# A change to a kernel

A Trainium2 kernel in raw Bass. Each change is traced through the code before it is run; then its result is given, and at the end why.

## The inputs

From the reference program:

~~~python
D_MODEL = 1024
BATCH = 1
SEQ = 1024
DEPTH = 2
DEC_BATCH = 8
DEC_SEQ = 16
PAST_LEN = 512
CHUNK = 64
N_MIXERS = 2
N_A = (DEPTH + 1) // 2
N_B = DEPTH // 2
A_HEADS = 16
A_KV_HEADS = 4
A_HEAD_DIM = D_MODEL // A_HEADS
A_GROUP = A_HEADS // A_KV_HEADS
IDX_HEADS = 8
IDX_DIM = 64
TOPK_MAX = 256
Q_BLOCK = 128
A_SPLITS = [A_HEADS * A_HEAD_DIM, A_KV_HEADS * A_HEAD_DIM, A_KV_HEADS * A_HEAD_DIM,
            IDX_HEADS * IDX_DIM, IDX_DIM, IDX_HEADS]
A_IN = sum(A_SPLITS)
GLA_HEADS = 4
GLA_DK = D_MODEL // 2 // GLA_HEADS
GLA_DV = D_MODEL // GLA_HEADS
GLA_RANK = 16
GLA_TAU = 16.0
GLA_CHUNK = 64
B_SPLITS = [GLA_HEADS * GLA_DK, GLA_HEADS * GLA_DK, GLA_HEADS * GLA_DV, D_MODEL, GLA_RANK]
B_IN = sum(B_SPLITS)
D_FF = 4 * D_MODEL
EPS = 1e-6
kernel_name = 'dsa_gla_streaming_encoder_step'
_drawn_inputs = setup_inputs
def setup_inputs(seed: int = 0) -> dict:
    key = jax.random.key(seed)
    ks = jax.random.split(key, 20)
    f32 = jnp.float32
    nrm = lambda k, shp, s: jax.random.normal(k, shp, f32) * s
    return {
        'x_prompt': nrm(ks[0], (BATCH, SEQ, D_MODEL), 1.0),
        'x_sample': nrm(ks[1], (DEC_BATCH, DEC_SEQ, D_MODEL), 1.0),
        'cache_k': nrm(ks[2], (N_A, DEC_BATCH, PAST_LEN, A_KV_HEADS, A_HEAD_DIM), 1.0),
        'cache_v': nrm(ks[3], (N_A, DEC_BATCH, PAST_LEN, A_KV_HEADS, A_HEAD_DIM), 1.0),
        'cache_kidx': nrm(ks[4], (N_A, DEC_BATCH, PAST_LEN, IDX_DIM), 1.0),
        'state_gla': nrm(ks[5], (N_B, DEC_BATCH, GLA_HEADS, GLA_DK, GLA_DV), 1.0),
        'norm_mix': 1.0 + nrm(ks[6], (DEPTH, D_MODEL), 0.01),
        'norm_ffn': 1.0 + nrm(ks[7], (DEPTH, D_MODEL), 0.01),
        'norm_final': 1.0 + nrm(ks[8], (D_MODEL,), 0.01),
        'a_w_in': nrm(ks[9], (N_A, D_MODEL, A_IN), D_MODEL ** -0.5),
        'a_w_o': nrm(ks[10], (N_A, A_HEADS * A_HEAD_DIM, D_MODEL), (A_HEADS * A_HEAD_DIM) ** -0.5),
        'b_w_in': nrm(ks[11], (N_B, D_MODEL, B_IN), D_MODEL ** -0.5),
        'b_w_a2': nrm(ks[12], (N_B, GLA_RANK, GLA_HEADS * GLA_DK), GLA_RANK ** -0.5),
        'b_b_a': nrm(ks[13], (N_B, GLA_HEADS * GLA_DK), 0.1),
        'b_norm': 1.0 + nrm(ks[14], (N_B, GLA_DV), 0.01),
        'b_w_o': nrm(ks[15], (N_B, GLA_HEADS * GLA_DV, D_MODEL), (GLA_HEADS * GLA_DV) ** -0.5),
        'ffn_w_up': nrm(ks[16], (DEPTH, D_MODEL, D_FF), D_MODEL ** -0.5),
        'ffn_w_down': nrm(ks[17], (DEPTH, D_FF, D_MODEL), D_FF ** -0.5),
    }
def setup_inputs(seed=0):
    import zlib
    import numpy as np
    out = dict(_drawn_inputs(seed))
    spreads = {}
    factors = {}
    for name, (base, spread) in spreads.items():
        noise = np.random.default_rng([zlib.crc32(name.encode()), seed]).standard_normal(out[name].shape)
        drawn = base * np.exp(spread * noise) if base else spread * noise
        out[name] = __import__('jax').numpy.asarray(drawn.astype(out[name].dtype))
    for name, factor in factors.items():
        out[name] = (out[name] * factor).astype(out[name].dtype)
    return out
~~~

## The kernel

This version passes the check below. Parts that the changes do not touch are left out, as marked.

~~~python
from contextlib import ExitStack
import numpy as np
import concourse.bass as bass
from concourse import mybir
F32 = mybir.dt.float32
F32R = mybir.dt.float32r
U32 = mybir.dt.uint32
BF16 = mybir.dt.bfloat16
F16 = mybir.dt.float16
ACT = mybir.ActivationFunctionType
ALU = mybir.AluOpType
AX = mybir.AxisListType
P = 128
D = 1024
KB = D // P
SEQ, DEC_B, DEC_T, PAST = 1024, 8, 16, 512
NT_P = SEQ // P
NT = NT_P + 1
TOK = NT * P
GRP = 3
NG = NT // GRP
GW = GRP * P
HEADS, KVH, HD = 16, 4, 64
IH, ID = 8, 64
# ... lines 25 to 27 left out
GH, DK, DV, RANK = 4, 128, 256, 16
# ... lines 29 to 31 left out
CW = 256
# ... lines 33 to 36 left out
NEG = -1.0e30
LEVELS = (64, 32, 16, 8, 4, 2, 1)
# ... lines 39 to 53 stand in the diff
    def ps(self, name, shape, dt=F32):
        return self.ctx.enter_context(self.nc.psum_tensor(f"{self.name}_{name}", shape, dt))
    def sem(self, name):
        self.sems.append(self.nc.alloc_semaphore(f"{self.name}_{name}"))
        return self.sems[-1]
class TwoSlots:
    def __init__(self, *slots):
        self.slots = slots
    def __getitem__(self, at):
        return self.slots[at[1]][(at[0],) + tuple(at[2:])]
class Shared:
    def __init__(self, nc, ctx, name, ident, weights=True, raw0=None):
        def sb(what, shape, dt=F32):
            return ctx.enter_context(nc.sbuf_tensor(f"{name}_{what}", shape, dt))
        self.ident, self.sb = ident, sb
        self.xhi, self.xlo = sb("xT_hi", [P, KB, TOK], F32R), sb("xT_lo", [P, KB, TOK], F32R)
        if raw0 is not None:
            self.raw0 = raw0
        if weights:
            self.add_weights(first_raw=raw0 is not None)
    def add_first_raw(self):
        self.raw0 = self.sb("w_raw0", [P, KB, CW])
    def add_weights(self, first_raw=False):
        sb = self.sb
        self.raw = TwoSlots(self.raw0, sb("w_raw1", [P, KB, CW])) if first_raw else sb("w_raw", [P, 2, KB, CW])
# ... lines 79 to 85 stand in the diff
        self.order = order if order is not None else range(NT)
# ... lines 87 to 93 stand in the diff
        else:
            self.stored = [b.sem(tag + "y_stored0"), b.sem(tag + "y_stored1")]
        if self.normed:
            self.junk = b.sb(tag + "sq_junk", [P, D])
            self.g = b.sb(tag + "gamma", [P, D])
            self.ss, self.ms, self.rstd = b.sb(tag + "sumsq", [P, NT]), b.sb(tag + "meansq", [P, NT]), b.sb(tag + "rstd", [P, NT])
            self.mhalf = b.sb(tag + "mhalf", [P, 1])
            self.u = b.sb(tag + "u", [P, 2, D])
            self.gamma_in, self.sumsq_ready = b.sem(tag + "gamma_in"), b.sem(tag + "sumsq_ready")
            self.mhalf_ready, self.ms_ready, self.rstd_ready = b.sem(tag + "mhalf_ready"), b.sem(tag + "ms_ready"), b.sem(tag + "rstd_ready")
            self.u_ready = b.sem(tag + "u_ready")
        self.t_done, self.hi_done, self.lo_done = b.sem(tag + "t_done"), b.sem(tag + "thi_done"), b.sem(tag + "tlo_done")
# ... lines 106 to 111 left out
    def wait_tile(self, e, t):
        if self.src_sb is None:
            if t >= self.there:
                e.wait_ge(self.tile_in[t % self.XS], 16 * (t // self.XS + 1 - (t % self.XS < self.there)))
        else:
            self.ready(e, t)
    def load_gamma(self, e):
        if self.normed:
            e.dma_start(self.g[:, :], bc(self.gamma, D)).then_inc(self.gamma_in, 16)
    def load(self, e, t):
        if t < self.there:
            return
        if t >= self.XS:
            if self.normed:
# ... lines 126 to 131 stand in the diff
            self.wait_tile(e, t)
# ... lines 133 to 136 left out
    def act_hi(self, e, t):
        for half in range(2):
            e.wait_ge(self.t_done, 2 * t + half + 1)
            e.activation(self.sh.xhi[:, 4 * half:4 * half + 4, self.cols(t)],
                         self.psT[:, (2 * t + half) % self.ring, :].rearrange("p (k c) -> p k c", k=4), ACT.Copy).then_inc(self.hi_done, 1)
# ... lines 142 to 187 left out
    def sp_store(self, e, t):
        e.wait_ge(self.u_ready, t + 1)
        e.dma_start(self.y(t), self.u[:, t % 2, :]).then_inc(self.stored[t % 2], 16)
    def sp_stored(self, e):
        e.wait_ge(self.stored[0], 16 * ((NT + 1) // 2))
        e.wait_ge(self.stored[1], 16 * (NT // 2))
    def wait_ready(self, e, tiles):
        e.wait_ge(self.lo_done, 2 * tiles)
# ... lines 196 to 202 stand in the diff
        self.pre = pre
# ... lines 204 to 223 stand in the diff
        self.units = units = []
        orders = orders or {}
        for ci, c in enumerate(chunks):
# ... lines 227 to 240 left out
        self.n_stores = []
# ... lines 242 to 247 left out
    def slot(self, ci):
        return (self.slot0 + ci) % 2
# ... lines 250 to 253 left out
    def splits(self, ci):
        return ci
# ... lines 256 to 305 left out
    def sp_store(self, sp, u):
        if u["stores"]:
            sp.wait_ge(self.unit_out, u["i"] + 1)
        for dst, view in u["stores"]:
            sp.dma_start(dst, view(self.stage[:, u["i"] % self.NB, :])).then_inc(self.stored[u["i"] % self.NB], 16)
# ... lines 311 to 313 left out
    def sp_chunks(self, sp):
        for ci in range(len(self.chunks)):
            self.sp_load_w(sp, ci + 2)
            for u in self.of[ci]:
                self.sp_store(sp, u)
# ... lines 319 to 325 stand in the diff
        i, NA = u["i"], self.NA
        if u is self.of[u["c"]][0] and u["c"] > 0:
            pe.wait_ge(self.wlo_done, self.splits(u["c"]))
        if i >= NA:
            pe.wait_ge(self.unit_out, i - NA + 1)
        s, last, n = self.slot(u["c"]), KB * len(TERMS) - 1, 0
        w, x = (self.sh.whi, self.sh.wlo), (self.sh.xhi, self.sh.xlo)
        for k in range(KB):
            if i == 0 and self.first and k % (KB // 2) == 0:
                pe.wait_ge(self.w0lo_done, k // (KB // 2) + 1)
# ... lines 336 to 344 left out
    def pe_narrow(self, pe, us):
        i0, NA = us[0]["i"], self.NA
        pe.wait_ge(self.wlo_done, self.splits(us[0]["c"]))
        if us[-1]["i"] >= NA:
            pe.wait_ge(self.unit_out, us[-1]["i"] - NA + 1)
        assert us[0]["c"] == len(self.chunks) - 1
        s, last, n = self.slot(us[0]["c"]), KB * 2 - 1, 0
        for k in range(KB):
            for x in (self.sh.xhi, self.sh.xlo):
                for u in us:
                    mm = pe.matmul(self.acc[u["p0"]:u["p0"] + u["m"], u["i"] % NA, 0:GW], self.sh.raw[:, s, k, 0:u["m"]],
                                   x[:, k, u["g"] * GW:(u["g"] + 1) * GW].bitcast(F32), start=(n == 0), stop=(n == last))
# ... lines 357 to 362 stand in the diff
            e.wait_ge(self.unit_done, i + 1 - self.pre)
        if i >= NB:
            e.wait_ge(self.unit_out, i - NB + 1)
        if u["stored_before"]:
            e.wait_ge(self.stored[i % NB], u["stored_before"])
    def act_evacuate(self, act, u):
# ... lines 369 to 371 left out
        act.activation(self.stage[0:m, s, 0:n], self.acc[0:m, u["i"] % self.NA, 0:n], ACT.Copy, scale=scale).then_inc(self.unit_out, 1)
# ... lines 373 to 378 left out
    def dve_evacuate(self, dve, u):
# ... lines 380 to 383 left out
        if u["op"] == "resid":
            cols = self.h[:, u["t"], u["c"] * CW:u["c"] * CW + n]
            if self.residual is not None:
                dve.wait_ge(self.res_in[s], 16 * (i // self.NB + 1))
                dve.tensor_tensor(cols, src, self.res[:, s, 0:n], ALU.add).then_inc(self.unit_out, 1)
            else:
                dve.tensor_tensor(cols, src, cols, ALU.add).then_inc(self.unit_out, 1)
        elif u["op"] == "silu":
            dve.wait_ge(self.sig_done, u["sig_before"] + 1)
            dve.tensor_tensor(self.stage[rows, s, 0:n], src, self.sig[rows, s, 0:n], ALU.mult).then_inc(self.unit_out, 1)
        elif u["op"] == "copy":
            dve.tensor_copy(self.stage[rows, s, 0:n], src).then_inc(self.unit_out, 1)
# ... lines 396 to 407 stand in the diff
                              gamma=next_gamma, banks=st.psT if st else None)
        spilled = b.sem("spilled") if spill else None
        NCH = len(chunks)
        head_units = gm.of[0] if st is not None else []
# ... lines 412 to 418 stand in the diff
                    st.load(sp, 0)
                    st.load_gamma(sp)
                if not preset:
# ... lines 422 to 484 left out
            def _(pe):
                if st:
                    st.pe_transpose(pe, 0)
                    for t in range(NT):
                        if t + 1 < NT:
                            st.pe_transpose(pe, t + 1)
                        st.wait_ready(pe, t + 1)
# ... lines 492 to 497 left out
                for u in tail_units:
                    gm.pe_unit(pe, u)
# ... lines 500 to 507 stand in the diff
                    for t in range(NT):
                        st.dve_norm(dve, t)
                        if t == 0 and not preset:
# ... lines 511 to 527 left out
                        tail.dve_lo(dve, u["t"] - 2)
                if tail:
# ... lines 530 to 536 stand in the diff
    DU = NT * (D // 512)
    with Block(nc, name) as b:
        up_raw, up_hi, up_lo = (z[:, 0, :, :] for z in (sh.raw, sh.whi, sh.wlo))
# ... lines 540 to 547 left out
        up_done, dn_done, added = b.sem("up_done"), b.sem("dn_done"), b.sem("added")
        relu_done, sq_done = b.sem("relu_done"), b.sem("sq_done")
        hid_hi_done, hid_lo_done = b.sem("hid_hi_done"), b.sem("hid_lo_done")
        next_done = b.sem("next_done")
        tail = TokenStage(b, sh, src_sb=h, gamma=next_gamma, y=y,
                          ready=lambda e, t: e.wait_ge(added, (NCH - 1) * DU + 2 * (t + 1)))
        def up_src(i):
            return w_up[:, bass.ds(i * CW, CW)].rearrange("(k p) n -> p k n", p=P)
        def dn_src(i):
            return w_down[bass.ds(i * CW, CW), :].rearrange("(k p) n -> p k n", p=P)
        def chunks_loop(e, body):
            body(0, True, False)
# ... lines 560 to 566 stand in the diff
                tail.load_gamma(sp)
                if y is not None:
# ... lines 569 to 572 left out
            def _(act):
                act.dma_start(up_raw, up_src(1)).then_inc(up_in, 16)
                def body(i, first, last):
                    act.wait_ge(dn_in, i * 16 + 16)
                    if not first:
                        act.wait_ge(dn_done, i * DU)
# ... lines 579 to 585 stand in the diff
                        act.wait_ge(relu_done, i * UU + (u + 1))
                        act.activation(hid_hi[:, j, g * GW:(g + 1) * GW], relu[:, u % 2, :], ACT.Square)\
# ... lines 588 to 625 left out
            def _(pe):
                w_up_s, w_dn_s = (up_hi, up_lo), (dn_hi, dn_lo)
                x_s, hid_s = (sh.xhi, sh.xlo), (hid_hi, hid_lo)
                def body(i, first, last):
                    if not first:
# ... lines 631 to 636 stand in the diff
                        for k in range(KB):
                            for a, c in TERMS:
                                mm = pe.matmul(up_acc[:, u % 3, 0:GW], w_up_s[a][:, k, j * P:(j + 1) * P],
# ... lines 640 to 642 left out
                        mm.then_inc(up_done, 1)
                    pe.wait_ge(dn_lo_done, i + 1)
                    for v in range(DU):
                        t, half = v // 2, v % 2
                        if v % (2 * GRP) == 0:
                            pe.wait_ge(hid_lo_done, i * UU + FB * (t // GRP + 1))
# ... lines 649 to 707 left out
CHOICE = [5, 7, 6, 4, 3, 2]
# ... lines 709 to 719 left out
    def __init__(self, b, score, done=None):
        self.score, self.top8 = score, b.sb("top8", [P, 8])
        self.top8_done, self.replaced, self.bias_done = b.sem("top8_done"), b.sem("replaced"), b.sem("bias_done")
        self.rounds = 0
        self.done = dict(done or {})
# ... lines 725 to 739 left out
    def __init__(self, b, score, y):
        self.score, self.y = score, y
        n = len(SEARCHED)
        self.f, self.zero = b.sb("probe", [P, n], U32), b.sb("zero", [P, n], U32)
        self.least, self.balance, self.accept = (b.sb(x, [P, n]) for x in ("least", "balance", "accept"))
        self.signs = b.sb("signs", [P, n, SEQ], BF16)
        self.begun, self.least_set = b.sem("begun"), b.sem("least_set")
        self.probed, self.balanced = b.sem("probed"), b.sem("balanced")
        self.judged, self.stepped, self.settled = b.sem("judged"), b.sem("stepped"), b.sem("settled")
# ... lines 749 to 785 left out
class Found:
    PARTS = 5
    def __init__(self, b, score, y):
        self.score, self.y = score, y
        self.sums, self.rank, self.mark = b.sb("found_sums", [P, SEQ]), b.sb("found_rank", [P, SEQ], F16), b.sb("found_mark", [P, SEQ], BF16)
        self.above, self.count, self.accept, self.need = (b.sb(f"found_{x}", [P, 1]) for x in ("above", "count", "accept", "need"))
        self.done, self.bias_done, self.n = b.sem("found_done"), b.sem("found_bias_done"), 0
# ... lines 793 to 798 left out
    def dve_part(self, dve, i, part):
# ... lines 800 to 823 left out
        else:
            self.step(dve.scalar_tensor_tensor(sc, sc, at, rank, ALU.is_lt, ALU.max))
# ... lines 826 to 839 stand in the diff
        q_in, q_split = b.sb("q_in", [P, 2, IH, P]), b.sb("q_split", [P, 2, IH, P], F32R)
# ... lines 841 to 843 left out
        slot = b.ps("slot", [P, 2, 2, 512])
# ... lines 845 to 858 left out
        q_loaded = [b.sem("q_loaded0"), b.sem("q_loaded1")]
# ... lines 860 to 866 stand in the diff
        steps = [[("s_new", 0, 0), ("s_turn", 0, 0)]]
        for x in range(DEC_B):
            steps.append([("s_turn", x + 1, 0)][:x + 1 < DEC_B] + [("s_dots", x, 0)])
# ... lines 870 to 944 left out
        for kind, x, ih in plan:
# ... lines 946 to 948 left out
                ring_no[kind, x, ih] = len(ring_no)
# ... lines 950 to 956 stand in the diff
                    t = CHOICE[x]
# ... lines 958 to 1023 left out
            def _(pool):
# ... lines 1025 to 1035 left out
                splits = 1
                for kind, t, ih in plan:
                    if kind == "index" and ih == IH - 1 and NUMBER[t] + 2 < len(CHOICE):
                        pool.wait_ge(gm.wlo_done, gm.splits(splits))
                        q_lo(NUMBER[t] + 2)
                        pool.wait_ge(q_lo_done, NUMBER[t] + 3)
                    elif kind == "unit" and t is gm.of[t["c"]][-1] and t["c"] + 2 < len(chunks):
                        splits = t["c"] + 2
# ... lines 1044 to 1050 stand in the diff
                    for c in range(4):
                        mm = pe.transpose(slot[:, r, 0, c * P:(c + 1) * P],
# ... lines 1053 to 1212 left out
                        ch.dve_round(dve, t)
# ... lines 1214 to 1220 stand in the diff
    PAIRS, PB, L_S = KVH // 2, PAST // P, PAST + DEC_T
    assert DEC_B * PAIRS == HEADS
    SR = 3
    N = NT * HEADS
# ... lines 1225 to 1240 left out
    key_bank, prep_bank, bank_of, banks = {}, {}, {}, 1
# ... lines 1242 to 1254 left out
    def outs(g):
        first = start_of[SAMPLE] // GH4
        return g + max(0, min(g - first, HEADS // GH4))
    STORES = lambda t: PAIRS * 2 * GH4 if t == SAMPLE else 1
# ... lines 1259 to 1261 left out
    late = [t for t in CHOICE if t in left]
# ... lines 1263 to 1272 left out
    with Block(nc, name) as b:
# ... lines 1274 to 1279 left out
        q_split = b.sb("q_split", [P, 2, HEADS, P], F32R)
        q_s, q_new = b.sb("q_streams", [P, PAIRS, DEC_B, P]), pre_q[:, 0:PAIRS * GH4 * P].rearrange("p (a g n) -> p a g n", a=PAIRS, g=GH4)
        PR = 2 * SR + 2
# ... lines 1283 to 1289 stand in the diff
        open_, none = b.sb("open", [P, T0, T0 * P]), b.sb("none", [P, L_S // 2])
        rows_of = b.sb("rows_of", [P, DEC_B, P], BF16)
        rows_done = b.sem("rows_done")
        LR = 4
# ... lines 1294 to 1300 stand in the diff
        k_loaded, v_loaded = b.sem("k_loaded"), b.sem("v_loaded")
# ... lines 1302 to 1307 left out
        qk_done, masked, exp_done = b.sem("qk_done"), b.sem("masked"), b.sem("exp_done")
# ... lines 1309 to 1320 stand in the diff
                    for r in range(2):
# ... lines 1322 to 1324 left out
                def load_next():
# ... lines 1326 to 1329 left out
                    for i in range(2):
                        t = ORDER[i]
                        sp.wait_ge(o_stored[i], 16 * STORES(t))
# ... lines 1333 to 1363 left out
                for i, t in enumerate(ORDER):
# ... lines 1365 to 1368 left out
                    sp.wait_ge(o_done, outs(KVH * (i + 1)))
                    if t != SAMPLE:
                        sp.dma_start(o[t * P:(t + 1) * P, :], ot[:, i % 2, :]).then_inc(o_stored[i % 2], 16)
                        continue
                    rows = o[SEQ:TOK, :].rearrange("(s t) (a c) -> a t s c", t=DEC_T, a=PAIRS)
                    for r in range(2):
                        for g in range(GH4):
                            p0, c0 = r * HD + g * DEC_T, (r * GH4 + g) * HD
# ... lines 1377 to 1384 stand in the diff
                pool.memset(q_s[:, :, :, :], 0.0).then_inc(qs_zero, 1)
# ... lines 1386 to 1648 left out
def same_frame_table():
    m = np.zeros((2, P, DEC_B, P), np.float32)
    for s in range(DEC_B):
        for x in range(P // DEC_T):
            for f in range(DEC_T):
# ... lines 1654 to 1665 stand in the diff
        az, ez, lz = b.sb("az", [P, HW]), b.sb("ez", [P, HW]), b.sb("lz", [P, HW])
        la, bcum = b.sb("la", [P, HW]), b.sb("b", [P, 2, HW])
        dist, dec = b.sb("dist", [P, 2, HW]), b.sb("dec", [P, 2, HW])
        X, A = b.sb("X", [P, XR, HW]), b.sb("A", [P, 2, HW])
# ... lines 1670 to 1693 left out
        units, plan = list(gm.units), []
# ... lines 1695 to 1722 left out
        while units:
# ... lines 1724 to 1730 stand in the diff
                    i, cols = t % 2, slice(t * P, (t + 1) * P)
                    if t >= 2:
                        sp.wait_ge(z_done, t - 1)
                    sp.dma_start(a[0:RANK, i, :], aT[:, cols]).then_inc(in_a[i], 16)
# ... lines 1735 to 1739 left out
                    sp.dma_start(q[:, i, :, :], qT[:, cols].rearrange("(h p) n -> p h n", p=P)).then_inc(in_qk[i], 16)
                    sp.dma_start(k[:, i, :, :], kT[:, cols].rearrange("(h p) n -> p h n", p=P)).then_inc(in_qk[i], 16)
# ... lines 1742 to 1947 left out
def state_phase(nc, name, sh, A_d, qe_d, kdT_d, v, g, ends, b_norm, state, stream_of, prompt_state, sample_state, next_w, early):
# ... lines 1949 to 1960 left out
    with Block(nc, name) as b:
# ... lines 1962 to 1977 left out
        qs_done, kds_done = b.sem("qs_done"), b.sem("kds_done")
# ... lines 1979 to 1985 stand in the diff
                    t, x = ST_ORDER[i], i % R
# ... lines 1987 to 1989 left out
                    if i > 0 and t < NT_P:
                        sp.dma_start(kdT[:, x, :], kdT_d[rw, :]).then_inc(att_in[x], 16)
# ... lines 1992 to 2189 left out
def encoder(nc, x_prompt, x_sample, cache_k, cache_v, cache_kidx, state_gla, norm_mix, norm_ffn, norm_final,
# ... lines 2191 to 2194 left out
    xp, xs = x_prompt[0], x_sample.rearrange("b t d -> (b t) d")
    yp, ys = y_prompt[0], y_sample.rearrange("b t d -> (b t) d")
# ... lines 2197 to 2199 left out
    k_s, v_s = (flat(z[0], "b t h d -> (b t) (h d)") for z in (k_sample, v_sample))
    ki_p, ki_s = kidx_prompt[0, 0], flat(kidx_sample[0], "b t d -> (b t) d")
    c_k, c_v = (flat(z[0], "b s h d -> b s (h d)") for z in (cache_k, cache_v))
    def dram(name, rows, cols):
        return nc.dram_tensor(name, (rows, cols), F32, kind="Internal").ap()
    qT, qiT, wt, o = dram("qT", D, TOK), dram("qiT", IH * ID, TOK), dram("wt", TOK, IH), dram("o", TOK, D)
    gq, gk, ga = dram("gq", GH * DK, TOK), dram("gk", GH * DK, TOK), dram("ga", RANK, TOK)
    gv, gg, hd = dram("gv", TOK, D), dram("gg", TOK, D), dram("hd", TOK, D)
    A_d, qe_d, kdT_d = dram("A", TOK, GH * P), dram("qe", TOK, GH * P), dram("kdT", TOK, GH * P)
    def either(p, s):
        return lambda t: p[t * P:(t + 1) * P, :] if t < NT_P else s[:, :]
# ... lines 2211 to 2215 left out
    def both(f, g):
# ... lines 2217 to 2222 stand in the diff
        with nc.Block() as block:
            @block.sync
# ... lines 2225 to 2227 left out
        tile_of = lambda d: (lambda t: d[t * P:(t + 1) * P, :])
        QW, KW, IW = HEADS * HD, KVH * HD, IH * ID
        w0 = a_w_in[0]
        tail = A_IN - CW
        first = [chunk(w0, tail, CW, "N", "copy",
                       both(to_N(either(ki_p, ki_s), 0, ID, CW - IH - ID), to_N(tile_of(wt), 0, IH, CW - IH)))]
        first += [chunk(w0, QW + 2 * KW + c, CW, "T", "copy", to_T(qiT, c)) for c in range(0, IW, CW)]
        rest = [chunk(w0, QW, CW, "N", "copy", to_N(either(k_p, k_s))),
                chunk(w0, QW + KW, CW, "N", "copy", to_N(either(v_p, v_s)))]
        rest += [chunk(w0, c, CW, "T", HD ** -0.5, to_T(qT, c)) for c in range(0, QW, CW)]
        spare, spare_2 = (ctx.enter_context(ExitStack()) for _ in range(2))
        with ExitStack() as scope:
            score = scope.enter_context(nc.sbuf_tensor("score", [P, SCORE_AT[NT_P]], F32))
            s_bias = scope.enter_context(nc.sbuf_tensor("s_bias", [P, PAST + DEC_T], BF16))
# ... lines 2242 to 2256 stand in the diff
        first += [chunk(w1, HK + c, CW, "T", "copy", to_T(gk, c)) for c in range(0, HK, CW)]
        first += [chunk(w1, 2 * HK + 2 * D, RANK, "T", "copy", to_T(ga, 0))]
        rest = [chunk(w1, 2 * HK + c, CW, "N", "copy", to_N(tile_of(gv), c)) for c in range(0, D, CW)]
        rest += [chunk(w1, 2 * HK + D + c, CW, "N", "copy", to_N(tile_of(gg), c)) for c in range(0, D, CW)]
        early = [ctx.enter_context(nc.sbuf_tensor(f"early_{what}", [P, n], F32))
                 for what, n in (("A", HK), ("qe", HK), ("kdT", HK), ("v", D))]
# ... lines 2263 to 2281 stand in the diff
        state_phase(nc, "state", sh, A_d, qe_d, kdT_d, gv, gg, ends, b_norm[0], state_gla[0], stream_of,
# ... lines 2283 to 2291 stand in the diff
           (1, 1, GH, DK, DV), (1, DEC_B, DEC_T, KVH, HD), (1, DEC_B, DEC_T, KVH, HD), (1, DEC_B, DEC_T, ID),
# ... lines 2293 to 2307 left out
~~~

## The check

Each version is built for the chip and then run in the instruction-level simulator with its race detector on. The run must end, and the outputs must be finite and agree with the reference within bounds. A version can fail by a data race, a semaphore race, a deadlock, NaN or inf, wrong values, a read of memory that it has not written, or a refusal by the build. The simulator fills memory that was never written with NaN and refuses most reads of bytes that still belong to an earlier tile. The race detector takes semaphore waits and drains, with what follows from them, as order. Queue order serves between TensorE's matmuls and transposes, except in the row-tile case below; on another engine it does not order a compute instruction's write after an earlier compute instruction's read, whatever the distance. It also counts as data races, when nothing orders them, two engines on one PSUM bank and 32-partition quadrant, reads included; two matmuls from different row tiles of one tiling mode into one bank and quadrant; and two Pool instructions in which different Q7 cores both read or both write the same 16 partitions, the cores being counted from each operand's start partition. A wait on an engine's compute instruction covers its earlier compute instructions. Most reads of SBUF or PSUM bytes last written under another tensor's name are refused, padding included.

## Change 1, to the kernel above

~~~diff
--- before.py
+++ after.py
@@ -39,15 +39,18 @@
 def bc(ap, n):
     return ap.rearrange("(a n) -> a n", a=1).broadcast_to([P, n])
 class Block:
+    ended = []
     def __init__(self, nc, name):
         self.nc, self.name, self.ctx, self.sems = nc, name, ExitStack(), []
+    def program(self):
+        if Block.ended:
+            self.nc.clear_and_free_semaphores(Block.ended)
+        Block.ended = self.sems
+        return self.nc.Block()
     def __enter__(self):
         self.ctx.__enter__()
         return self
     def __exit__(self, *a):
-        if a[0] is None:
-            self.nc.clear_and_free_semaphores(self.sems)
-            self.nc.all_engine_barrier()
         return self.ctx.__exit__(*a)
     def sb(self, name, shape, dt=F32):
         return self.ctx.enter_context(self.nc.sbuf_tensor(f"{self.name}_{name}", shape, dt))
@@ -79,7 +82,7 @@
         self.whi, self.wlo = sb("w_hi", [P, 2, KB, CW], F32R), sb("w_lo", [P, 2, KB, CW], F32R)
 class TokenStage:
     XS = 4
-    def __init__(self, b, sh, tag="", src_dram=None, src_sb=None, ready=None, gamma=None, y=None, order=None, banks=None, there=()):
+    def __init__(self, b, sh, tag="", src_dram=None, src_sb=None, ready=None, gamma=None, y=None, order=None, banks=None, there=(), last_stored=None):
         self.b, self.sh, self.src_dram, self.src_sb, self.gamma, self.y = b, sh, src_dram, src_sb, gamma, y
         self.ready = ready
         self.normed = gamma is not None
@@ -87,7 +90,7 @@
         self.tile_in = [b.sem(f"{tag}tile_in{i}") for i in range(self.XS)]
         if src_dram is not None:
             self.x = TwoSlots(*there, *(b.sb(f"{tag}x_in{i}", [P, D]) for i in range(len(there), self.XS)))
-        self.there = len(there)
+        self.there, self.last_stored = len(there), last_stored
         if y is None:
             self.psT = banks if banks is not None else b.ps(tag + "psT", [P, 2, 512])
             self.ring = self.psT.shape[1]
@@ -126,6 +129,8 @@
                 e.wait_ge(self.u_ready, t - self.XS + 1)
             else:
                 e.wait_ge(self.t_done, 2 * (t - self.XS + 1))
+        if t == NT - 1 and self.last_stored is not None:
+            e.wait_ge(*self.last_stored)
         e.dma_start(self.x[:, t % self.XS, :], self.src_dram(self.order[t])).then_inc(self.tile_in[t % self.XS], 16)
     def act_sumsq(self, e, t):
         if self.normed:
@@ -196,7 +201,7 @@
 TERMS = ((0, 0), (0, 1), (1, 0))
 class Gemm:
     NB = 4
-    def __init__(self, b, sh, chunks, preset, slot0=0, h=None, residual=None, next_w=None, acc_ring=4, loaded=False, orders=None, banks=None, pre=0):
+    def __init__(self, b, sh, chunks, preset, slot0=0, h=None, residual=None, next_w=None, acc_ring=4, loaded=False, orders=None, banks=None, pre=0, last_slot=None):
         self.b, self.sh, self.chunks, self.preset, self.h, self.residual = b, sh, chunks, preset, h, residual
         self.next_w, self.slot0 = next_w, slot0
         NB, self.NA = self.NB, acc_ring
@@ -204,20 +209,21 @@
         if banks is None:
             self.acc = b.ps("acc", [P, self.NA, 512])
         else:
-            own = b.ps("acc", [P, self.NA - banks.shape[1], 512])
-            self.acc = TwoSlots(*(z[:, i, :] for z in (banks, own) for i in range(z.shape[1])))
+            self.acc = TwoSlots(*(z if z is not None else b.ps(f"acc{i}", [P, 512]) for i, z in enumerate(banks)))
         if any(c["out"] for c in chunks):
-            self.stage = b.sb("stage", [P, NB, GW])
+            own = b.sb("stage", [P, NB - (last_slot is not None), GW])
+            self.stage = TwoSlots(*(own[:, i, :] for i in range(own.shape[1])), *([last_slot[0][:, 0:GW]] if last_slot else []))
         self.w_in = [b.sem("w_in0"), b.sem("w_in1")]
         self.whi_done, self.wlo_done = b.sem("whi_done"), b.sem("wlo_done")
         self.first, self.loaded = not preset, loaded
         if self.first:
             self.w0_in = [b.sem("w0_in0"), b.sem("w0_in1")]
             self.w0hi_done, self.w0lo_done = b.sem("w0hi_done"), b.sem("w0lo_done")
-        self.unit_done, self.unit_out = b.sem("unit_done"), b.sem("unit_out")
+        self.unit_done, self.unit_out, self.next_done = b.sem("unit_done"), b.sem("unit_out"), b.sem("next_done")
         if any(c["op"] == "silu" for c in chunks):
             self.sig, self.sig_done = b.sb("sigmoid", [P, NB, CW]), b.sem("sig_done")
-        self.stored = [b.sem(f"stored{i}") for i in range(NB)]
+        self.late = last_slot is not None
+        self.stored = [b.sem(f"stored{i}") for i in range(NB - self.late)] + ([last_slot[1]] if self.late else [])
         self.res_in = [b.sem(f"res_in{i}") for i in range(NB)]
         if residual is not None:
             self.res = b.sb("residual", [P, NB, CW])
@@ -319,7 +325,7 @@
                 if u["i"] + self.NB < len(self.units):
                     self.sp_load_res(sp, self.units[u["i"] + self.NB])
     def sp_end(self, sp):
-        for s in range(self.NB):
+        for s in range(self.NB - self.late):
             if self.n_stores[s]:
                 sp.wait_ge(self.stored[s], self.n_stores[s])
     def pe_unit(self, pe, u):
@@ -357,6 +363,22 @@
                     if n == last:
                         mm.then_inc(self.unit_done, 1)
                 n += 1
+    def pe_next_unit(self, pe, form, x):
+        i = len(self.units) + x
+        if x == 0:
+            pe.wait_ge(self.wlo_done, self.splits(len(self.chunks)))
+        pe.wait_ge(self.unit_out, i - self.NA + 1)
+        s, last, n = self.slot(len(self.chunks)), KB * len(TERMS) - 1, 0
+        w, xT = (self.sh.whi, self.sh.wlo), (self.sh.xhi, self.sh.xlo)
+        for k in range(KB):
+            for a, c in TERMS:
+                if form == "T":
+                    lhs, rhs = w[a][:, s, k, x * P:(x + 1) * P], xT[c][:, k, 0:GW]
+                else:
+                    lhs, rhs = xT[c][:, k, x * P:(x + 1) * P], w[a][:, s, k, :]
+                mm = pe.matmul(self.acc[:, i % self.NA, 0:GW if form == "T" else CW], lhs, rhs, start=(n == 0), stop=(n == last))
+                n += 1
+        mm.then_inc(self.next_done, 1)
     def wait_unit(self, e, u):
         i, NB = u["i"], self.NB
         if i >= self.pre:
@@ -396,12 +418,14 @@
         else:
             dve.tensor_scalar(self.stage[rows, s, 0:n], src, u["op"], None, ALU.mult).then_inc(self.unit_out, 1)
 def gemm_phase(nc, name, sh, chunks, preset=False, slot0=0, src_dram=None, gamma=None, residual=None, h=None, next_w=None,
-               next_gamma=None, spill=(), loaded=False, order=None, there=(), banks=None, pre=0):
+               next_gamma=None, spill=(), loaded=False, order=None, there=(), banks=None, pre=0, follow=None, last_stored=None):
     with Block(nc, name) as b:
         st = tail = None
         gm = Gemm(b, sh, chunks, preset, slot0, h, residual, next_w, loaded=loaded, orders={0: order} if order else None, banks=banks, pre=pre)
         if src_dram is not None:
-            st = TokenStage(b, sh, src_dram=src_dram, gamma=gamma, banks=b.ps("psT", [P, 4, 512]), order=order, there=there)
+            st = TokenStage(b, sh, src_dram=src_dram, gamma=gamma, banks=b.ps("psT", [P, 4, 512]), order=order, there=there, last_stored=last_stored)
+            if last_stored is not None:
+                b.sems.append(last_stored[0])
         if next_gamma is not None:
             last = {u["t"]: u for u in gm.of[-1]}
             tail = TokenStage(b, sh, tag="next_", src_sb=h, ready=lambda e, t: e.wait_ge(gm.unit_out, last[t]["i"] + 1),
@@ -412,7 +436,7 @@
         body_units = [u for u in gm.units[pre:] if not (st is not None and u["c"] == 0) and not (tail and u["c"] == NCH - 1)]
         tail_units = gm.of[-1] if tail else []
         assert all(u["form"] == "N" for u in head_units)
-        with nc.Block() as block:
+        with b.program() as block:
             @block.sync
             def _(sp):
                 if st:
@@ -500,8 +524,14 @@
                     if u["t"] >= 2:
                         tail.pe_transpose(pe, u["t"] - 2)
                 if tail:
+                    tail.wait_ready(pe, GRP)
+                    gm.pe_next_unit(pe, follow, 0)
                     tail.pe_transpose(pe, NT - 2)
                     tail.pe_transpose(pe, NT - 1)
+                    gm.pe_next_unit(pe, follow, 1)
+                elif follow:
+                    gm.pe_next_unit(pe, follow, 0)
+                    gm.pe_next_unit(pe, follow, 1)
             @block.vector
             def _(dve):
                 if st:
@@ -530,7 +560,9 @@
                     tail.dve_norm(dve, NT - 1)
                     tail.dve_lo(dve, NT - 2)
                     tail.dve_lo(dve, NT - 1)
-def mlp_phase(nc, name, sh, h, w_up, w_down, next_gamma, next_w=None, y=None, banks=None):
+                if follow:
+                    dve.wait_ge(gm.next_done, 2)
+def mlp_phase(nc, name, sh, h, w_up, w_down, next_gamma, next_w=None, y=None, banks=None, pre=0):
     NCH = FF // CW
     FB = CW // P
     UU = NG * FB
@@ -560,7 +592,7 @@
             with e.Fori(1, NCH - 1) as i:
                 body(i, False, False)
             body(NCH - 1, False, True)
-        with nc.Block() as block:
+        with b.program() as block:
             @block.sync
             def _(sp):
                 sp.dma_start(dn_raw, dn_src(0)).then_inc(dn_in, 16)
@@ -579,7 +611,8 @@
                     act.activation(dn_hi, dn_raw, ACT.Copy).then_inc(dn_hi_done, 1)
                     for u in range(UU):
                         g, j = u // FB, u % FB
-                        act.wait_ge(up_done, i * UU + (u + 1))
+                        if not (first and u < pre):
+                            act.wait_ge(up_done, i * UU + (u + 1 - pre))
                         if not (first and u < 2):
                             act.wait_ge(hid_lo_done, i * UU + (u - 1))
                         act.activation(relu[:, u % 2, :], up_acc[:, u % 3, 0:GW], ACT.Relu).then_inc(relu_done, 1)
@@ -631,6 +664,8 @@
                         pe.wait_ge(up_lo_done, i)
                     for u in range(UU):
                         g, j = u // FB, u % FB
+                        if first and u < pre:
+                            continue
                         if not (first and u < 3):
                             pe.wait_ge(relu_done, i * UU + (u - 2))
                         n = 0
@@ -826,14 +861,15 @@
             self.wait(dve)
             dve.tensor_scalar(sc, sc, NEG, None, ALU.mult).then_inc(self.bias_done, 1)
 def project_and_score_phase(nc, name, sh, chunks, slot0, qiT, wt, ki_out, score, cache_ki, ki_new, same_frame, s_bias, found,
-                            k_new, cache_k, qT, pre_k, pre_nk, pre_q):
+                            k_new, cache_k, qT, pre_k, pre_nk, pre_q, banks, oT, last_stored):
     L_S, PB, CR = PAST + DEC_T, PAST // P, 3
     GH4, PAIRS = HEADS // KVH, KVH // 2
     assert len(chunks) == 2 + KVH
     PAD = (-TOPK_S) % 8
     S_ROUNDS = (TOPK_S + PAD) // 8
     with Block(nc, name) as b:
-        gm = Gemm(b, sh, chunks, True, slot0, acc_ring=2, orders={len(chunks) - 1: (2, 0, 1)})
+        gm = Gemm(b, sh, chunks, True, slot0, acc_ring=2, orders={len(chunks) - 1: (2, 0, 1)}, banks=banks, pre=2,
+                  last_slot=(oT, last_stored))
         ch, se = Choice(b, score), Search(b, score, found)
         kiin = pre_k[:, :].rearrange("p (t r d) -> p t r d", t=NT_P, r=2)
         ki_hi, ki_lo = b.sb("ki_hi", [P, SEQ], F32R), b.sb("ki_lo", [P, SEQ], F32R)
@@ -860,7 +896,7 @@
         q_hi_done, q_lo_done = b.sem("q_hi_done"), b.sem("q_lo_done")
         w_done, turned, ki_hi_done, ki_lo_done = b.sem("w_done"), b.sem("turned"), b.sem("ki_hi_done"), b.sem("ki_lo_done")
         dots_done, relu_done, scored, filled = b.sem("dots_done"), b.sem("relu_done"), b.sem("scored"), b.sem("filled")
-        FIRST = 4
+        FIRST = 6
         plan, units = [], list(gm.units[FIRST:])
         rounds = [t for t in CHOICE if t not in SEARCHED for _ in range(ROUNDS)]
         bits = list(range(BITS + 1))
@@ -950,7 +986,7 @@
             if kind == "index":
                 score_no[kind, x, ih] = len(score_no)
         ring_at = {m: item for item, m in ring_no.items()}
-        with nc.Block() as block:
+        with b.program() as block:
             @block.sync
             def _(sp):
                 def load_q(x):
@@ -1044,7 +1080,7 @@
                         gm.pool_w_lo(pool, splits)
             @block.tensor
             def _(pe):
-                for u in gm.units[:FIRST]:
+                for u in gm.units[gm.pre:FIRST]:
                     gm.pe_unit(pe, u)
                 pe.wait_ge(ki_loaded, 32)
                 for r in range(2):
@@ -1214,7 +1250,7 @@
         return ch.done
 ATT_ORDER = [NT_P, 7, 6, 5, 4, 1, 3, 0, 2]
 def attention_phase(nc, name, ident, qT, k_out, v_out, score, cache_k, cache_v, k_new, v_new, s_bias, o, found, begun,
-                    pre_k, pre_nk, pre_q, spare_w, spare_x, next_w):
+                    pre_k, pre_nk, pre_q, spare_w, spare_x, next_w, oT_tile, q_stored, ot_last, last_stored):
     SAMPLE, ORDER = NT_P, ATT_ORDER
     PROMPT = [t for t in ORDER if t != SAMPLE]
     GH4 = HEADS // KVH
@@ -1283,7 +1319,8 @@
         probs_T = b.sb("probs_T", [P, PR, SEQ])
         ck_of = lambda s: ck[:, (s - 1) % SR, :, :] if s else ck0
         ck, cv = (probs_T[:, i * SR:(i + 1) * SR, :].rearrange("p s (k c) -> p s k c", k=PB) for i in range(2))
-        oT = b.sb("oT", [P, 2, 2 * P])
+        oT = oT_tile[:, :].rearrange("p (q c) -> p q c", q=2)
+        b.sems.append(q_stored[0])
         ck0 = pre_k[:, :].rearrange("p (k c) -> p k c", k=PB)
         nk, nkT = pre_nk[:, 2 * KVH * HD:3 * KVH * HD], b.sb("new_kT", [P, PAIRS, P])
         nv, ckT = b.sb("new_v", [DEC_T, DEC_B, KVH * HD]), b.sb("cached_kT", [P, 2, PAST])
@@ -1294,7 +1331,7 @@
         lg = b.sb("logits", [P, LR, SEQ])
         nm = b.sb("neg_max", [P, 4])
         den, rden = b.sb("den", [P, 4, GH4]), b.sb("rden", [P, 2, GH4])
-        ot = b.sb("o_tile", [P, 2, D])
+        ot = TwoSlots(ot_last[:, :], b.sb("o_tile", [P, D]))
         slot = b.ps("slot", [P, 2, 2, 512])
         psT = b.ps("psT", [P, 2, 512])
         pv = b.ps("pv", [P, 2, 512])
@@ -1309,12 +1346,14 @@
         turned, turned_out, pv_done = b.sem("turned"), b.sem("turned_out"), b.sem("pv_done")
         values_done, oT_out, turned_back = b.sem("values_done"), b.sem("oT_out"), b.sem("turned_back")
         rden_done, o_done = b.sem("rden_done"), b.sem("o_done")
-        o_stored = [b.sem("o_stored0"), b.sem("o_stored1")]
-        with nc.Block() as block:
+        o_stored = [last_stored, b.sem("o_stored1")]
+        with b.program() as block:
             @block.sync
             def _(sp):
                 def load_q(x):
                     t = PROMPT[x]
+                    if x == 0:
+                        sp.wait_ge(*q_stored)
                     if x >= 2:
                         sp.wait_ge(q_hi_done, x - 1)
                         sp.wait_ge(q_lo_done, x - 1)
@@ -1377,8 +1416,7 @@
                             tile = ot[p0:p0 + DEC_T, i % 2, :].rearrange("p (s a d) -> p s a d", a=PAIRS, d=HD)
                             for a in range(PAIRS):
                                 sp.dma_start(rows[a][:, :, c0:c0 + HD], tile[:, :, a, :]).then_inc(o_stored[i % 2], 16)
-                for i in range(2):
-                    sp.wait_ge(o_stored[i], 16 * sum(STORES(ORDER[j]) for j in range(i, NT, 2)))
+                sp.wait_ge(o_stored[1], 16 * sum(STORES(ORDER[j]) for j in range(1, NT, 2)))
                 sp.wait_ge(next_in, 48)
             @block.gpsimd
             def _(pool):
@@ -1654,12 +1692,12 @@
                 m[0, x * DEC_T + f, s, s * DEC_T + f] = 1.0
                 m[1, s * DEC_T + f, s, x * DEC_T + f] = 1.0
     return m
-def project_and_level_phase(nc, name, sh, chunks, slot0, qT, kT, aT, w_a2, b_a, masks, starts, ends, A_d, qe_d, kdT_d, v, early):
+def project_and_level_phase(nc, name, sh, chunks, slot0, qT, kT, aT, w_a2, b_a, masks, starts, ends, A_d, qe_d, kdT_d, v, early, banks):
     HW = GH * P
     NL = len(LEVELS)
     XR = 3
     with Block(nc, name) as b:
-        gm = Gemm(b, sh, chunks, True, slot0)
+        gm = Gemm(b, sh, chunks, True, slot0, banks=banks)
         mask, start = b.sb("mask", [P, NL + 1, P]), b.sb("start", [P, 2, HW])
         wa, a = b.sb("wa", [RANK + 1, HW]), b.sb("a", [RANK + 1, 2, P])
         q, k = b.sb("q", [P, 2, GH, P]), b.sb("k", [P, 2, GH, P])
@@ -1724,7 +1762,7 @@
             unit()
         def halves(x, w):
             return x.rearrange("p (n two w) -> p n two w", two=2, w=w)
-        with nc.Block() as block:
+        with b.program() as block:
             @block.sync
             def _(sp):
                 def load(t):
@@ -1979,7 +2017,7 @@
         s_stored, next_in = b.sem("s_stored"), b.sem("next_in")
         nxt = TokenStage(b, sh, tag="next_", src_sb=lambda i: og[:, i % 2, :],
                          ready=lambda e, i: e.wait_ge(og_done, GH * (i + 1)), order=ST_ORDER)
-        with nc.Block() as block:
+        with b.program() as block:
             @block.sync
             def _(sp):
                 def load(i):
@@ -2217,6 +2255,7 @@
         return lambda u: f(u) + g(u)
     def chunk(w, c0, n, form, op, out):
         return dict(w=w[:, c0:c0 + n], form=form, op=op, out=out)
+    Block.ended = []
     with ExitStack() as ctx:
         ident = ctx.enter_context(nc.sbuf_tensor("ident", [P, P], F32))
         ident_in = ctx.enter_context(nc.semaphore("ident_in"))
@@ -2242,15 +2281,24 @@
             found = scope.enter_context(nc.sbuf_tensor("found", [P, len(SEARCHED)], U32))
             pre = [scope.enter_context(nc.sbuf_tensor(f"pre_{what}", [P, n], F32))
                    for what, n in (("k", PAST // P * KVH * HD), ("nk", 3 * KVH * HD), ("q", DEC_B * (P + DEC_T)))]
+            oT = scope.enter_context(nc.sbuf_tensor("oT", [P, 4 * P], F32))
+            q_last, o_last = nc.alloc_semaphore("q_last_stored"), nc.alloc_semaphore("o_last_stored")
             with ExitStack() as inner:
                 sh = Shared(nc, inner, "proj0", ident)
-                gemm_phase(nc, "proj0a", sh, first, src_dram=either(xp, xs), gamma=norm_mix[0], next_w=rest[0]["w"])
+                acc2 = inner.enter_context(nc.psum_tensor("acc2", [P, 2, 512], F32))
+                acc2 = [acc2[:, i, :] for i in range(2)]
+                assert sum(NT if c["form"] == "N" else NG * c["w"].shape[1] // P for c in first) % 4 == 1
+                gemm_phase(nc, "proj0a", sh, first, src_dram=either(xp, xs), gamma=norm_mix[0], next_w=rest[0]["w"],
+                           banks=[None, *acc2, None], follow="N")
                 begun = project_and_score_phase(nc, "proj0b", sh, rest, len(first) % 2, qiT, wt, ki_p, score,
-                                                cache_kidx[0], ki_s, same_frame, s_bias, found, k_s, c_k, qT, *pre)
+                                                cache_kidx[0], ki_s, same_frame, s_bias, found, k_s, c_k, qT, *pre,
+                                                acc2, oT, q_last)
             spare_w = spare.enter_context(nc.sbuf_tensor("spare_w", [P, KB * CW], F32, side="right"))
             spare_x = spare_2.enter_context(nc.sbuf_tensor("spare_x", [P, 2 * D], F32, side="right"))
+            ot_last = spare_2.enter_context(nc.sbuf_tensor("ot_last", [P, D], F32, side="right"))
+            q_stores = 16 * sum(NT if c["form"] == "N" else NG * CW // P for c in rest) // 4
             attention_phase(nc, "att", ident, qT, k_p, v_p, score, c_k, c_v, k_s, v_s, s_bias, o, found, begun,
-                            *pre, spare_w, spare_x, a_w_o[0][:, 0:CW])
+                            *pre, spare_w, spare_x, a_w_o[0][:, 0:CW], oT, (q_last, q_stores), ot_last, o_last)
         w1 = b_w_in[0]
         HK = GH * DK
         first = [chunk(w1, c, CW, "T", DK ** -0.5, to_T(gq, c)) for c in range(0, HK, CW)]
@@ -2263,19 +2311,21 @@
         ends = ctx.enter_context(nc.sbuf_tensor("ends", [P, GH * (NT_P + DEC_B)], F32))
         with ExitStack() as scope:
             sh = Shared(nc, scope, "mid", ident, raw0=spare_w[:, :].rearrange("p (k c) -> p k c", k=KB))
+            acc3 = scope.enter_context(nc.psum_tensor("acc3", [P, 3, 512], F32))
+            ring = [*(acc3[:, i, :] for i in range(3)), None]
             with ExitStack() as inner:
                 h = inner.enter_context(nc.sbuf_tensor("h0", [P, NT, D], F32))
                 gemm_phase(nc, "out0", sh, [chunk(a_w_o[0], c, CW, "N", "resid", None) for c in range(0, D, CW)],
                            src_dram=tile_of(o), residual=either(xp, xs), h=h, next_w=ffn_w_up[0][:, 0:CW],
                            next_gamma=norm_ffn[0], loaded=True, order=ATT_ORDER,
-                           there=[spare_x[:, i * D:(i + 1) * D] for i in range(2)])
+                           there=[spare_x[:, i * D:(i + 1) * D] for i in range(2)], banks=ring, follow="T",
+                           last_stored=(o_last, 16 * (KVH // 2 * 2 * (HEADS // KVH) + 4)))
                 spare_2.close()
-                acc3 = inner.enter_context(nc.psum_tensor("acc3", [P, 3, 512], F32))
-                mlp_phase(nc, "mlp0", sh, h, ffn_w_up[0], ffn_w_down[0], norm_mix[1], next_w=first[0]["w"], banks=acc3)
+                mlp_phase(nc, "mlp0", sh, h, ffn_w_up[0], ffn_w_down[0], norm_mix[1], next_w=first[0]["w"], banks=acc3, pre=2)
                 gemm_phase(nc, "proj1a", sh, first, preset=True, next_w=rest[0]["w"],
-                           spill=[(tile_of(hd)(t), h[:, t, :]) for t in range(NT)], banks=acc3, pre=2)
+                           spill=[(tile_of(hd)(t), h[:, t, :]) for t in range(NT)], banks=ring, pre=2)
             project_and_level_phase(nc, "proj1b", sh, rest, len(first) % 2, gq, gk, ga, b_w_a2[0], b_b_a[0],
-                                    masks, starts, ends, A_d, qe_d, kdT_d, gv, early)
+                                    masks, starts, ends, A_d, qe_d, kdT_d, gv, early, ring)
         spare.close()
         sh = Shared(nc, ctx, "end", ident, weights=False)
         sh.add_first_raw()
@@ -2283,9 +2333,13 @@
                     gla_prompt[0, 0], gla_sample[0], b_w_o[0][:, 0:CW], early)
         sh.add_weights(first_raw=True)
         h = ctx.enter_context(nc.sbuf_tensor("h1", [P, NT, D], F32))
+        acc3 = ctx.enter_context(nc.psum_tensor("acc3_1", [P, 3, 512], F32))
         gemm_phase(nc, "out1", sh, [chunk(b_w_o[0], c, CW, "N", "resid", None) for c in range(0, D, CW)],
-                   loaded=True, residual=tile_of(hd), h=h, next_w=ffn_w_up[1][:, 0:CW], next_gamma=norm_ffn[1])
-        mlp_phase(nc, "mlp1", sh, h, ffn_w_up[1], ffn_w_down[1], norm_final, y=either(yp, ys))
+                   loaded=True, residual=tile_of(hd), h=h, next_w=ffn_w_up[1][:, 0:CW], next_gamma=norm_ffn[1],
+                   banks=[*(acc3[:, i, :] for i in range(3)), None], follow="T")
+        mlp_phase(nc, "mlp1", sh, h, ffn_w_up[1], ffn_w_down[1], norm_final, y=either(yp, ys), banks=acc3, pre=2)
+        nc.clear_and_free_semaphores(Block.ended)
+        nc.all_engine_barrier()
 INPUTS = ["x_prompt", "x_sample", "cache_k", "cache_v", "cache_kidx", "state_gla", "norm_mix", "norm_ffn",
           "norm_final", "a_w_in", "a_w_o", "b_w_in", "b_w_a2", "b_b_a", "b_norm", "b_w_o", "ffn_w_up", "ffn_w_down"]
 OUTPUTS = [(1, SEQ, D), (DEC_B, DEC_T, D), (1, 1, SEQ, KVH, HD), (1, 1, SEQ, KVH, HD), (1, 1, SEQ, ID),
~~~

### Trace

1. The hunks in order.
- `Block`: the clear moves from `__exit__` to `program()` of the next block, and the barrier after it goes.
- `TokenStage`: gains `last_stored`, a wait before the load of t = NT-1.
- `Gemm`: `banks` becomes a list of NA slots; `stage` may take its last slot from outside; adds `next_done`; `stored[3]` may be a foreign semaphore; `sp_end` skips that slot.
- `pe_next_unit`: two matmul units of the next phase.
- `gemm_phase`: `follow`, `last_stored`, `dve.wait_ge(gm.next_done, 2)`.
- `mlp_phase`: `pre`, skipping the first two up units.
- `project_and_score_phase`: banks acc2, `pre=2`, FIRST 4 to 6, last slot in `oT` with `q_last`.
- `attention_phase`: foreign `oT`, slot 0 of `ot` in `ot_last`, `o_stored[0]` = `o_last`, a new wait in `load_q`, end wait only for slot 1.
- `project_and_level_phase` and `state_phase`: `program()`, and `banks` for the former.
- `encoder`: new tensors, two semaphores, `q_stores`, acc2 and acc3, a final clear.

2. Clears. Block k+1 allocates its semaphores before `program()` frees those of block k, so the two sets are distinct. Block k+2 allocates after that, and its increments come after the whole program of k+1. Can a cleared semaphore still be in use? The clear is issued after the `nc.Block()` of k ended, as before. The foreign ones, `q_last` and `o_last`, join `b.sems` of the consumer (`b.sems.append(q_stored[0])`, `b.sems.append(last_stored[0])`), so they are cleared after the consumer. Two sets of roughly 60 stay below the 256 on the core, of which some are reserved. This holds provided the builder's block end joins the engines, which the printed lines do not show.

3. PSUM banks. proj0a: `banks=[None, *acc2, None]` gives slot 1 = acc2[0], slot 2 = acc2[1]. Its units are 9 + 6 + 6 = 21, and 21 % 4 = 1, so next units 21 and 22 land in slots 1 and 2. proj0b has `acc_ring=2`, so its units 0 and 1 use acc2[0] and acc2[1]. These match. Banks used in proj0a: 4 for psT, 2 for acc2, 2 own, total 8.
 out0: 4 chunks of 9 = 36 units, 36 % 4 = 0, next units in slots 0 and 1 = acc3[0], acc3[1]; the mlp reads `up_acc[:, u % 3]` for u = 0, 1. These match. psT 4 + acc3 3 + own 1 = 8. out1 is the same with a psT of 2 banks.

4. `pe_next_unit` for form "T": x selects j = x, group 0, columns 0:GW. The mlp has FB = 2, so u = 0, 1 are g = 0, j = 0, 1. It waits `tail.wait_ready(pe, GRP)`, tiles 0 to 2, which are the columns 0:384. For form "N": lhs `xT[c][:, k, x*P:(x+1)*P]`, token tiles 0 and 1, matching units 0 and 1 of a k chunk. Reuse of a bank waits `unit_out >= i - NA + 1`: for i = 21 that is 18, unit 17 (the last in slot 1) out. Good.

5. mlp counts. `up_done` is increased UU - 2 times in the first body. With UU = 6, Activation waits `i * 6 + u + 1 - 2`: u = 2 waits 1, u = 5 waits 4; body 1, u = 0 waits 5. PE's `relu_done` wait at u = 3 is 1, since Activation still does relu for u = 0 and 1. The counts agree.

6. Space in out0, where `ot_last` adds 4 KiB because `spare_2` closes only after it. In bytes: xT 73728, raw 8192 + 8192, whi and wlo 32768, h0 36864, ident 512, ends 256, early 10240, spare_x 8192, two own x slots 8192, residual 4096, junk 4096, gamma 4096, u 8192, small columns about 112, ot_last 4096. The sum is 211824. The Trainium skill's SBUF page gives 224 KiB less 16 KiB of scratch, about 208 KiB. It fits by about 1,000 bytes, apart from anything in omitted lines.

7. `o_last`. Slot 0 of attention takes ORDER indices 0, 2, 4, 6, 8. SAMPLE at 0 makes PAIRS * 2 * GH4 = 2 * 2 * 4 = 16 stores, the other four one each: 20 stores, 320. The wait is `16 * (KVH // 2 * 2 * (HEADS // KVH) + 4)` = 16 * (16 + 4) = 320. It is met exactly. out0 waits before its t = 8 load, tile ATT_ORDER[8] = 2, whose store is the one left open.

8. `q_last`. Does the wait in attention equal what proj0b increments? `q_stores = 16 * sum(NT if c["form"] == "N" else NG * CW // P for c in rest) // 4`. `rest` has two N chunks, 9 units each = 18. T chunks come from `range(0, QW, CW)` with QW = 1024, CW = 256: four chunks of 3 * 2 = 6 units, 24. The sum is 42. The expression multiplies first: 16 * 42 = 672, // 4 = 168. That is 10.5 stores, not a multiple of 16.

9. What arrives on it. `self.stored[u["i"] % self.NB]` with NB = 4 is `q_last` for i % 4 == 3. In 0..41 those are 3, 7, 11, 15, 19, 23, 27, 31, 35, 39: ten units. The order (2, 0, 1) in the last chunk permutes groups and does not change the indices. `pre=2` skips only matmuls of units 0 and 1. Each store adds 16. A N unit is one tile with one destination (`to_N(either(k_p, k_s))`), and a T unit one block [128, 384] of qT (`to_T(qT, c)`), whose bodies are omitted. With one destination each the final value is 160.

10. The waiter. SP in attention: `if x == 0: sp.wait_ge(*q_stored)`, that is `q_last >= 168`. No line of attention increments `q_last`; `o_stored` uses `o_last`. So 160 stays below 168, SP stops at the first prompt q load, q is never loaded, and the engines waiting for it stop. Could the omitted helpers emit more? Two destinations per T unit would give 4 + 12 = 16 stores, 256, and then 168 would be met with stores still flying, a race instead. A plain single-destination projection gives the hang.

11. Remaining place: `oT` is read by the store of unit 39, on whose slot `sp_end` has no wait, and attention writes `oT`. Only SP waits for it. Whether the writer of `oT` depends on SP passing that wait lies in omitted lines. Under the finding of step 10 this is secondary, as SP holds its later loads too.

12. Weighing: banks, ring positions, `up_done` counts, `o_last` and space close. The count in `q_stores` does not: 168 against 160, on every schedule. The forecast is a hang at the first `load_q` of the attention phase. A race at `oT` is only possible and rests on unseen lines.

Verdict before the run: it deadlocks (chance of passing: 5 in 100).

### Result

The version deadlocked.

~~~text
DeadlockException: Deadlock detected!
simulate(): machine quiescent with 16 timeline(s) still parked — deadlock:
  The program has branches, so an instruction said to be still to come may never run.
  Core 0: SP is stuck at I-3797 (DMACopy, kernel.py:1361): q_last_stored (Sem101) is 160 and must be >= 168. Everything found on this core that adds to it has run; SP I-1283 (DMACopy, kernel.py:316) is the last in program order.
  Core 0: PL is stuck at I-3905 (TensorCopy, kernel.py:1434): att_turned (Sem131) is 29 and must be >= 31. PE I-4181 (Matmult, kernel.py:1464) would add 1, but comes 3 instructions after I-4178, where PE is stuck; 219 more instructions would add to it.
  Core 0: DVE is stuck at I-7651 (TensorT
~~~

## Trying a fix

Steps 8 to 10 found this fault. SP's wait needs q_last_stored >= 168, which is q_stores rounded after the multiplication; the 160 is ten stores from proj0b. The floor has to fall on the unit count. The o_last count of step 7 has no such slip.

~~~diff
--- before.py
+++ after.py
@@ -2297,5 +2297,5 @@
             spare_x = spare_2.enter_context(nc.sbuf_tensor("spare_x", [P, 2 * D], F32, side="right"))
             ot_last = spare_2.enter_context(nc.sbuf_tensor("ot_last", [P, D], F32, side="right"))
-            q_stores = 16 * sum(NT if c["form"] == "N" else NG * CW // P for c in rest) // 4
+            q_stores = 16 * (sum(NT if c["form"] == "N" else NG * CW // P for c in rest) // 4)
             attention_phase(nc, "att", ident, qT, k_p, v_p, score, c_k, c_v, k_s, v_s, s_bias, o, found, begun,
                             *pre, spare_w, spare_x, a_w_o[0][:, 0:CW], oT, (q_last, q_stores), ot_last, o_last)
~~~

The wait becomes 16 * (42 // 4) = 160, the value that the run reached, so SP passes only once all ten stores have landed. No space or other count changes. What remains is what the hang hid: a write of oT that is not ordered behind SP's wait, or an end-of-block count in out0 or the MLPs. The `up_done` and `o_last` counts closed in the trace, so a pass is likely. Chance of passing: 82 in 100.

The patched version passed the check.

The first run's message gives 160 as all that slot 3 adds, and the passing run meets that wait and shows no race at `oT`; it was not run on a chip. The patch cures the fault: the wait stays and equals what arrives. `sp_end` still skips slot 3, unit 39's, and waits for the stores of units 40 and 41. Handing `gm.n_stores[3]` out of the projection phase would likely serve too.

## Why change 1 failed

A wait for at least a count passes only if that many increments can arrive, and each DMA adds 16 in all. That is the code's arithmetic. Before the change `sp_end` waited for every slot with its own `self.n_stores[s]`, inside the phase that issued the stores. A chip would hang too (not run): the Trainium skill's page on debugging hangs names unsatisfiable semaphore waits as a cause.

The trace in hindsight. Steps 8 to 10 decided it. Recounted: 42 units, ten of them in slot 3; 320 for `o_last`; 211824 bytes in out0; the `up_done` waits 1, 4 and 5. The first run settles step 9's assumption of one destination per unit, made with the helper bodies left out, and removes step 10's alternative of 256. Step 2's block-end join, its "roughly 60" semaphores and step 6's "roughly 196 KB" rested on left-out lines or estimates. Step 11's question stays open in the printed lines: in the patched version unit 39's store still reads `oT`, and `sp_end` still has no wait on its slot. The check found no race there, but the lines that order the writer of `oT` are left out.

To carry over. When a completion wait for one slot of a ring is moved to a later phase, count the stores of the units whose index falls in that slot and multiply by 16 last. If the number of units is not a multiple of the ring, the slots do not all have the same number of units: here slots 0 and 1 have eleven units, and the floor 42 // 4 is right only for slots 2 and 3. A target that is no multiple of 16 is a warning.
